# A change to a kernel

A Trainium2 kernel in Tile for eight cores. Each change is traced through the code before it is run; then its result is given, and at the end why.

## The inputs

From the reference program:

~~~python
D_MODEL = 1024
BATCH = 1
SEQ = 256
DEPTH = 2
N_SELF = DEPTH // 2
N_CROSS = DEPTH - N_SELF
N_DENSE = (DEPTH + 1) // 2
N_MOE = DEPTH // 2
CONV_WIDTH = 3
N_HEADS = 16
HEAD_DIM = D_MODEL // N_HEADS
BLOCK_Q = 128
D_FF = 2816
D_FF_EXPERT = 2816
N_EXPERTS = 8
TOP_K = 2
RMS_EPS = 1e-6
kernel_name = "yoco_shortconv_stickbreaking_moe"
_drawn_inputs = setup_float32
def setup_float32(seed: int = 0) -> dict:
    key = jax.random.key(0)
    ks = jax.random.split(key, 16)
    f32 = jnp.float32
    d = D_MODEL
    def nrm(k, shape, fan_in):
        return jax.random.normal(k, shape, f32) * (fan_in ** -0.5)
    def gain(k, shape):
        return 1.0 + 0.02 * jax.random.normal(k, shape, f32)
    return {
        "x": jax.random.normal(ks[0], (BATCH, SEQ, d), f32),
        "g_mix": gain(ks[1], (DEPTH, d)),
        "g_ffn": gain(ks[2], (DEPTH, d)),
        "g_final": gain(ks[3], (d,)),
        "a_w_in": nrm(ks[4], (N_SELF, d, 3 * d), d),
        "a_conv_w": nrm(ks[5], (N_SELF, CONV_WIDTH, d), CONV_WIDTH),
        "a_w_out": nrm(ks[6], (N_SELF, d, d), d),
        "g_kv": gain(ks[7], (d,)),
        "w_kv": nrm(ks[8], (d, 2 * d), d),
        "b_w_q": nrm(ks[9], (N_CROSS, d, d), d),
        "b_w_o": nrm(ks[10], (N_CROSS, d, d), d),
        "ffn_w_gu": nrm(ks[11], (N_DENSE, d, 2 * D_FF), d),
        "ffn_w_down": nrm(ks[12], (N_DENSE, D_FF, d), D_FF),
        "moe_w_router": nrm(ks[13], (N_MOE, d, N_EXPERTS), d),
        "moe_w_gu": nrm(ks[14], (N_MOE, N_EXPERTS, d, 2 * D_FF_EXPERT), d),
        "moe_w_down": nrm(ks[15], (N_MOE, N_EXPERTS, D_FF_EXPERT, d), D_FF_EXPERT),
    }
def setup_float32(seed=0):
    import zlib
    import numpy as np
    out = dict(_drawn_inputs(seed))
    spreads = {}
    factors = {}
    for name, (base, spread) in spreads.items():
        noise = np.random.default_rng([zlib.crc32(name.encode()), seed]).standard_normal(out[name].shape)
        drawn = base * np.exp(spread * noise) if base else spread * noise
        out[name] = __import__('jax').numpy.asarray(drawn.astype(out[name].dtype))
    for name, factor in factors.items():
        out[name] = (out[name] * factor).astype(out[name].dtype)
    return out
def setup_inputs():
    return {k: jnp.asarray(v).astype(jnp.bfloat16) for k, v in setup_float32(0).items()}
~~~

## The kernel

This version passes the check below. Parts that the changes do not touch are left out, as marked.

~~~python
import math
from contextlib import ExitStack
import numpy as np
import concourse.bass as bass
from concourse import mybir
F32 = mybir.dt.float32
BF = mybir.dt.bfloat16
U32 = mybir.dt.uint32
AF = mybir.ActivationFunctionType
ALU = mybir.AluOpType
AX = mybir.AxisListType
CORES = ("core_a", "core_b", "hbm")
G = [list(range(8))]
NEG = -1.0e30
SPC = 16.0
LNEXP = "natural_log_exp_and_others"
def input_shard_spec():
    return {
        "a_w_out": (None, None, CORES),
        "a_conv_w": (None, None, CORES),
        "b_w_q": (None, None, CORES),
        "b_w_o": (None, None, CORES),
        "ffn_w_down": (None, CORES, None),
        "moe_w_router": (None, CORES, None),
        "moe_w_gu": (None, CORES, None, None),
        "moe_w_down": (None, CORES, None, None),
        "g_ffn": (None, CORES),
    }
def kernel(tc, ins, outs):
# ... lines 30 to 47 left out
    ):
        keep = tc.keep_in_program_order
        def table(name):
            tc.keep_in_program_order(nc.scalar.preload_act_table_set(name))
        pid = nc.sync.partition_id()
        bufs = [ap.tile([128, 8, 256], BF, name="recv%d" % i) for i in range(2)]
        strecv = ap.tile([72, 256], F32, name="strecv")
# ... lines 55 to 58 left out
        hops = []
        def half(t, j):
            return t.rearrange("q (i j) -> q j i", j=2)[:, j]
        def psum(name):
            return pp.tile([128, 512], F32, name=name, tag="mm")
        def aux(name):
            return pq.tile([128, 512], F32, name=name, tag="aux", bufs=2)
        stream = []
        def wload(dst, src, ahead=3.3):
# ... lines 68 to 72 left out
            for p, c in reversed(stream):
                if flying + c > ahead:
                    tc.add_manual_dep(d.ins, p.ins.name, sync_dep, reason="pace")
# ... lines 76 to 80 left out
        xt = ap.tile([128, 2, 1024], BF, name="xt", tag="xt")
        nc.sync.dma_start(out=xt[:, 0, :], in_=x[0:128, :])
        nc.scalar.dma_start(out=xt[:, 1, :], in_=x[128:256, :])
        gst = ap.tile([8, 128], BF, name="gst")
        nc.scalar.dma_start(out=gst[:], in_=ins["g_mix"][0].rearrange("(k p) -> k p", p=128))
        gst2 = ap.tile([5, 128], BF, name="gst2")
# ... lines 87 to 89 left out
        onesb = ap.tile([128, 128], BF, name="onesb")
        nc.vector.memset(onesb[:], 1.0)
        ones512 = onesb[:].unsqueeze(1).broadcast_to([128, 4, 128])
        def warm(n):
            d = pq.tile([128, 512], F32, name="warm", tag="warm")
            for _ in range(n):
                tc.keep_in_program_order(
                    nc.tensor.matmul(d[:].rearrange("p (a b) -> p a b", a=4), onesb[:], ones512, start=True, stop=True)
                )
        warm(6)
        win = wp.tile([128, 8, 3, 128], BF, name="win")
# ... lines 101 to 105 left out
        wout = wp.tile([128, 8, 128], BF, name="wout")
        osrc = ins["a_w_out"][0].rearrange("(p k) c -> p k c", p=128)
        wload(wout[:].rearrange("p k c -> p (k c)"), osrc.rearrange("p k c -> p (k c)"))
        wfg = wp.tile([128, 8, 2, 352], BF, name="wfg")
# ... lines 110 to 114 left out
        wfd = wp.tile([128, 3, 1024], BF, name="wfd")
# ... lines 116 to 119 left out
        wkv = wp.tile([128, 8, 2, 128], BF, name="wkv")
        ksrc = ins["w_kv"].rearrange("(p k) (t c) -> p k t c", p=128, t=2)
        wq = wp.tile([128, 8, 128], BF, name="wq")
        qsrc = ins["b_w_q"][0].rearrange("(p k) c -> p k c", p=128)
        wo = wp.tile([128, 8, 128], BF, name="wo")
# ... lines 125 to 131 left out
        mgu = wp.tile([128, 8, 5632], BF, name="mgu")
# ... lines 133 to 140 left out
        mdn = {}
        for g, parts in enumerate(
            ((("md0", 22),), (("md1", 22),), (("win", 12), ("wout", 4), ("wfd", 6)), (("wfd", 6), ("wkv", 8), ("wq", 4), ("wo", 4)))
        ):
            k0 = 0
            for tag, n in parts:
                if (g, tag) == (3, "wfd"):
                    off = 6
                else:
                    off = 0
                    t = wp.tile([128, 12 if tag == "wfd" else n, 256], BF, name="mdn_" + tag, tag=tag)
# ... lines 152 to 163 left out
        def tri(name, dt, fill, keep, base, cm, step, op):
            t = ap.tile([128, 128], dt, name=name)
            nc.gpsimd.memset(t[:], keep)
            nc.gpsimd.affine_select(
                out=t[:], in_=t[:], compare_op=op, fill=fill, base=base, pattern=[[step, 128]], channel_multiplier=cm
            )
            return t
        identb = tri("identb", BF, 0.0, 1.0, 0, 1, -1, ALU.is_equal)
        identf = tri("identf", F32, 0.0, 1.0, 0, 1, -1, ALU.is_equal)
        onesf = ap.tile([128, 128], F32, name="onesf")
        nc.vector.memset(onesf[:], 1.0)
        nones = ap.tile([128, 128], BF, name="nones")
        nc.vector.memset(nones[:], -1.0)
        mean8 = ap.tile([8, 128], F32, name="mean8")
        nc.vector.memset(mean8[:], 1.0 / 1024)
        identz = ap.tile([128, 384], BF, name="identz")
# ... lines 180 to 183 left out
        mask3 = ap.tile([128, 384], BF, name="mask3")
        nc.vector.memset(mask3[:], 0.0)
        utri = tri("utri", BF, 0.0, 1.0, 0, -1, 1, ALU.is_gt)
        iot = ap.tile([128, 256], BF, name="iot")
        nc.gpsimd.iota(iot[:], pattern=[[1, 256]], base=0, channel_multiplier=0, allow_small_or_imprecise_dtypes=True)
        gkq = ap.tile([128, 2, 8], BF, name="gkq")
        wr = ap.tile([128, 8], BF, name="wr")
        gfr = ap.tile([1, 128], BF, name="gfr")
        gfq = ap.tile([32, 1024], BF, name="gfq")
        ecol = ap.tile([128, 1], F32, name="ecol")
        sel = ap.tile([72, 9], F32, name="sel")
# ... lines 195 to 205 left out
        spb = ap.tile([128, 1], F32, name="spb")
        nc.vector.memset(spb[:], math.exp(-SPC))
        eps = ap.tile([128, 1], F32, name="eps")
        nc.vector.memset(eps[:], 1e-6)
        def rstd_of(dst, mean, scale=1.0):
            nc.scalar.activation(dst, mean, AF.Ln, scale=scale, bias=eps[: dst.shape[0], :])
            nc.scalar.activation(dst, dst, AF.Exp, scale=-0.5)
        wl = ap.tile([128, 9], F32, name="wl")
        nc.vector.memset(wl[:], 0.0)
        on9 = ap.tile([128, 9], BF, name="on9")
        nc.vector.memset(on9[:], 0.0)
        nc.vector.memset(on9[:, 8:9], 1.0)
        ssq0 = ap.tile([128, 2], F32, name="ssq0")
        junk = ap.tile([128, 1024], BF, name="junk", tag="ys")
        hT = ap.tile([128, 8, 256], BF, name="hT", tag="b4")
        tps = []
        for j in range(2):
            tp = pp.tile([128, 8, 128], BF, name="tp", tag="mm")
# ... lines 224 to 226 left out
        gps = pq.tile([128, 1024], BF, name="gps", tag="aux", bufs=2)
        nc.tensor.transpose(gps[:, 0:8], gst[:], identb[0:8, 0:8])
        warm(4)
        gv = ap.tile([128, 8], F32, name="gv")
# ... lines 231 to 246 left out
        rs0 = ap.tile([128, 2], F32, name="rs0")
        rstd_of(rs0[:], ssq0[:], 1.0 / 1024)
        dg = ap.tile([128, 2, 128], F32, name="dg", tag="dg")
# ... lines 250 to 252 left out
        for t in range(3):
# ... lines 254 to 257 left out
            if t == 0:
# ... lines 259 to 262 left out
                gps2 = pq.tile([128, 1024], BF, name="gps2", tag="aux", bufs=2)
                nc.tensor.transpose(gps2[:, 0:5], gst2[:], identb[0:5, 0:5])
                gv2 = ap.tile([128, 5], F32, name="gv2")
                nc.scalar.copy(gv2[:], gps2[:, 0:5])
        rbq = ap.tile([128, 256], F32, name="rbq", tag="g1", bufs=2)
        nc.scalar.activation(rbq[:], psb[:, 0:256], AF.Square)
        rb0 = ap.tile([128, 256], F32, name="rb0", tag="rb", bufs=2)
        nc.scalar.copy(rb0[:], psb[:, 0:256])
        t1 = ap.tile([128, 256], F32, name="t1", tag="g1", bufs=2)
        u = ap.tile([128, 258], F32, name="u")
# ... lines 273 to 275 left out
        cv = ap.tile([128, 256], F32, name="cv", tag="u1", bufs=2)
# ... lines 277 to 279 left out
        t3 = ap.tile([128, 256], F32, name="t3", tag="sg", bufs=2)
        nc.vector.tensor_mul(t3[:], pin[2][:, 0:256], rb0[:])
        ym = ap.tile([128, 256], BF, name="ym", tag="mine", bufs=2)
        nc.vector.tensor_mul(ym[:], cv[:], t3[:])
        def send(dst, mine, rows=None, a2a=False, perm=False):
            sem = free_sems.pop(0)
            if perm:
                kw = dict(repeat="R (a b) f -> S (R a) b f", sizes={"b": 8})
            elif a2a:
                kw = dict(rearrange="R p S f -> S p R f")
            elif rows:
                kw = dict(repeat="R p f -> S (R p) f")
            else:
                kw = dict(repeat="R p f -> S p R f")
            cc.remote_dma_broadcast_einops(dst, mine, remote_sem=sem, **kw)
            return sem, dst
        def land(*sent):
            for sem, dst in sent:
                cc.wait_inc(sem, 16, acquire=[dst])
        def recv():
            hops.append(0)
            return bufs[len(hops) % 2]
        def stat_row(name, xT):
            sq = ap.tile([128, 256], BF, name="sq", tag="sq")
            nc.scalar.activation(sq[:], xT, AF.Square)
            p = aux("pst")
            nc.tensor.matmul(p[0:1, 0:256], onesb[:, 0:1], sq[:], start=True, stop=True)
            st = ap.tile([9, 256], F32, name=name, tag="st", bufs=2)[0:1, :]
            nc.scalar.copy(st, p[0:1, 0:256])
            return st
        def bcast_rstd(name, lhsT, st):
            p = aux("pbc")
            nc.tensor.matmul(p[:, 0:256], lhsT, st, start=True, stop=True)
            rb = ap.tile([128, 256], F32, name=name, tag="rb", bufs=2)
            rstd_of(rb[:], p[:, 0:256])
            return rb
# ... lines 316 to 318 left out
        sent = send(yall[:], ym[:], perm=True)
        p = psum("po")
        pid_p = nc.tensor.partition_id()
        for j in range(2):
            nc.tensor.matmul(
# ... lines 324 to 326 left out
                start=(j == 0),
                stop=False,
            )
        warm(12)
        land(sent)
        for k in range(8):
            nc.tensor.matmul(p[:, 0:256], wout[:, k, :], yall[:, k, :], start=False, stop=(k == 7))
        x1g = ap.tile([128, 256], BF, name="x1g", tag="mine", bufs=2)
        nc.vector.tensor_scalar_mul(x1g[:], p[:, 0:256], gv2[:, 3:4])
        h1, s1 = recv(), strecv[0:8, :]
        sent = send(h1[:], x1g[:])
        warm(3)
        st1 = stat_row("st1", p[:, 0:256])
        x1T = ap.tile([128, 256], F32, name="x1T", tag="xT", bufs=2)
        x1i = nc.vector.tensor_copy(x1T[:], p[:, 0:256])
        sent_st = send(s1, st1, 1)
        warm(6)
        land(sent, sent_st)
        with tc.issue_after(x1i.ins):
            e16 = ap.tile([128, 16], F32, name="e16")
            nc.vector.tensor_reduce(e16[:], identf[:].rearrange("p (r m) -> p m r", r=8), AX.X, ALU.add)
            selj = ap.tile([128, 2, 32], BF, name="selj")
            nc.gpsimd.memset(selj[:], 0.0)
            for j in range(2):
                nc.vector.tensor_copy(selj[:, j, :].rearrange("q (p i) -> q i p", i=2)[:, j], e16[:])
            rmask = ap.tile([128, 8], F32, name="rmask")
            nc.vector.tensor_scalar(rmask[:], iot[:, 0:8], ecol[:], None, ALU.is_equal)
        aT = ap.tile([128, 3, 256], BF, name="aT", tag="aT")
        for m in range(3):
            c0, c1 = m * 128, min(352, m * 128 + 128)
            w = c1 - c0
            pg = psum("pg")
            for k in range(8):
                nc.tensor.matmul(pg[:w, 0:256], wfg[:, k, 0, c0:c1], h1[:, k, :], start=(k == 0), stop=(k == 7))
            pu = psum("pu")
            for k in range(8):
                nc.tensor.matmul(pu[:w, 0:256], wfg[:, k, 1, c0:c1], h1[:, k, :], start=(k == 0), stop=(k == 7))
# ... lines 364 to 366 left out
            g1 = ap.tile([128, 256], F32, name="g1", tag="g1", bufs=2)
            sg = ap.tile([128, 256], F32, name="sg", tag="sg", bufs=2)
            u1 = ap.tile([128, 256], F32, name="u1", tag="u1", bufs=2)
# ... lines 370 to 373 left out
        dpart = ap.tile([128, 8, 256], BF, name="dpart", tag="b4")
        for m2 in range(4):
            p = psum("pd")
            for i in range(2):
                m = m2 * 2 + i
                for k in range(3):
                    w = 96 if k == 2 else 128
                    nc.tensor.matmul(
                        p[:, i * 256 : (i + 1) * 256],
# ... lines 383 to 386 left out
                    )
            dst = dpart[:, 2 * m2 : 2 * m2 + 2, :].rearrange("p a b -> p (a b)")
            if m2 % 2 == 0:
                nc.vector.tensor_copy(dst, p[:])
            elif m2 == 3:
                nc.vector.tensor_copy(dst[:, 0:224], p[:, 0:224])
                nc.scalar.copy(dst[:, 224:512], p[:, 224:512])
            else:
                nc.scalar.copy(dst, p[:])
        table(LNEXP)
        dall = recv()
        sent = send(dall[:], dpart[:], a2a=True)
        warm(9)
        gkf = ap.tile([128, 2, 8], F32, name="gkf")
        keep(nc.vector.tensor_scalar_mul(gkf[:, 0], gkq[:, 0], 1.0))
# ... lines 402 to 405 left out
        keep(nc.vector.tensor_scalar_mul(wl[:, 0:8], wr[:], gv2[:, 4:5]))
        p = psum("px2")
        nc.tensor.matmul(p[:, 0:256], identf[:], x1T[:], start=True, stop=False)
        land(sent)
        for k in range(8):
            nc.tensor.matmul(p[:, 0:256], identb[:], dall[:, k, :], start=False, stop=(k == 7))
        x2b = ap.tile([128, 256], BF, name="x2b", tag="mine", bufs=2)
        nc.vector.tensor_copy(x2b[:], p[:, 0:256])
        h2, s2 = recv(), strecv[0:8, :]
        sent = send(h2[:], x2b[:], perm=True)
        warm(3)
        st2 = stat_row("st2", p[:, 0:256])
        x2T = ap.tile([128, 256], F32, name="x2T", tag="xT", bufs=2)
        nc.vector.tensor_copy(x2T[:], p[:, 0:256])
        sent_st = send(s2, st2, 1)
        pgf = aux("pgf")
        nc.tensor.matmul(pgf[:, 0:128], onesb[0:1, :], gfr[:], start=True, stop=True)
        gf1 = ap.tile([128, 128], BF, name="gf1")
        nc.scalar.copy(gf1[:], pgf[:, 0:128])
        warm(4)
        land(sent, sent_st)
        za = [psum("z0"), psum("z1")]
        for z in za:
            nc.tensor.matmul(z[:, 0:384], identb[:], mask3[:], start=True, stop=False)
        pk = psum("pk")
        for k in range(8):
            nc.tensor.matmul(pk[:, 0:256], wkv[:, k, 0, :], h2[:, k, :], start=(k == 0), stop=(k == 7))
        rb2 = bcast_rstd("rb2", mean8[:], s2)
        kT = ap.tile([128, 256], BF, name="kT")
        nc.vector.tensor_mul(kT[:], pk[:, 0:256], rb2[:])
        pqr = psum("pqr")
        for k in range(8):
            nc.tensor.matmul(pqr[:, 0:256], wq[:, k, :], h2[:, k, :], start=(k == 0), stop=(k == 7))
        qT = ap.tile([128, 256], BF, name="qT")
        nc.vector.tensor_mul(qT[:], pqr[:, 0:256], rb2[:])
        for h in range(2):
            sl = slice(h * 64, h * 64 + 64)
            z = za[h]
            nc.tensor.matmul(z[:, 0:256], kT[sl, 0:128], qT[sl, :], start=False, stop=False)
            zl = nc.tensor.matmul(z[:, 256:384], kT[sl, 128:256], qT[sl, 128:256], start=False, stop=True)
        ptk = aux("ptk")
        for j in range(2):
            nc.tensor.matmul(
                ptk[:, j : j + 1], s2[:, j * 128 : (j + 1) * 128], mean8[:, 0:1], start=True, stop=True
            )
        pv = psum("pv")
        with tc.issue_after(zl.ins):
            for j in range(2):
                for k in range(8):
# ... lines 455 to 460 left out
                    )
            warm(3)
        sps = []
        for h in range(2):
            ab = ap.tile([128, 384], F32, name="ab", tag="ab", bufs=2)
            nc.vector.tensor_scalar_min(ab[:], za[h][:, 0:384], SPC)
            sps.append(ab)
        for ab in sps:
            keep(nc.scalar.activation(ab[:], ab[:], AF.Exp))
        for ab in sps:
            keep(nc.scalar.activation(ab[:], ab[:], AF.Ln, scale=math.exp(-SPC), bias=spb[:]))
        rt2 = ap.tile([128, 2], F32, name="rt2")
        rstd_of(rt2[:], ptk[:, 0:2])
        for h in range(2):
            sp = ap.tile([128, 384], BF, name="sp", tag="sp", bufs=2)
            nc.vector.scalar_tensor_tensor(sp[:], za[h][:, 0:384], SPC, sps[h][:], ALU.max, ALU.add)
            sps[h] = sp
        vv = ap.tile([128, 2, 128], BF, name="vv")
        for j in range(2):
            nc.vector.tensor_scalar_mul(vv[:, j, :], pv[:, j * 128 : (j + 1) * 128], rt2[:, j : j + 1])
        po = [aux("poh"), aux("poh")]
        omine = ap.tile([128, 256], BF, name="omine", tag="mine", bufs=2)
        ats = []
        for h in range(2):
            z, sp = za[h], sps[h]
            nc.tensor.matmul(z[:, 0:256], ntri[:], sp[:, 0:256], start=False, stop=True, skip_group_check=True)
            nc.tensor.matmul(z[:, 128:256], nones[:], sp[:, 256:384], start=False, stop=True, skip_group_check=True)
            nc.tensor.matmul(z[:, 256:384], ntri[:], sp[:, 256:384], start=False, stop=True, skip_group_check=True)
            at = ap.tile([128, 384], BF, name="at", tag="at", bufs=2)
            nc.scalar.activation(at[:], z[:, 0:384], AF.Exp)
            ats.append(at)
        for h in range(2):
            sl = slice(h * 64, h * 64 + 64)
            nc.tensor.matmul(po[0][sl, 0:128], vv[:, 0, sl], ats[h][:, 0:128], start=True, stop=True)
            nc.tensor.matmul(po[1][sl, 0:128], vv[:, 0, sl], ats[h][:, 128:256], start=True, stop=False)
            pol = nc.tensor.matmul(po[1][sl, 0:128], vv[:, 1, sl], ats[h][:, 256:384], start=False, stop=True)
        nc.scalar.copy(omine[:, 0:128], po[0][:, 0:128])
        nc.vector.tensor_copy(omine[:, 128:256], po[1][:, 0:128])
        oall = recv()
        sent = send(oall[:], omine[:], perm=True)
        p = psum("pwo")
        nc.tensor.matmul(p[:, 0:256], identf[:], x2T[:], start=True, stop=False)
        pt = [psum("pwt") for _ in range(2)]
        for j in range(2):
            nc.tensor.matmul(pt[j][:, 0:128], half(x2T[:], j), identf[:], start=True, stop=False)
        with tc.issue_after(pol.ins):
            warm(10)
        land(sent)
        for k in range(8):
            nc.tensor.matmul(p[:, 0:256], wo[:, k, :], oall[:, k, :], start=False, stop=(k == 7))
        x3T = ap.tile([128, 256], F32, name="x3T", tag="sg", bufs=2)
        nc.vector.tensor_copy(x3T[:], p[:, 0:256])
        sq3 = ap.tile([128, 256], BF, name="sq3", tag="sq")
        nc.scalar.activation(sq3[:], p[:, 0:256], AF.Square)
        pl = aux("pl")
        for j in range(2):
            for k in range(8):
                keep(nc.tensor.matmul(pt[j][:, 0:128], half(oall[:, k], j), wo[:, k, :], start=False, stop=(k == 7)))
            if j == 0:
                keep(nc.tensor.matmul(pl[0:9, 0:256], wl[:], x3T[:], start=True, stop=False))
        x3g = ap.tile([128, 2, 128], BF, name="x3g", tag="mine", bufs=2)
        x3t = ap.tile([128, 256], F32, name="x3t")
        for j in range(2):
            nc.vector.tensor_mul(x3g[:, j, :], pt[j][:, 0:128], gf1[:])
        nc.tensor.matmul(pl[0:9, 0:256], on9[:], sq3[:], start=False, stop=True)
        st3 = ap.tile([9, 256], F32, name="st3", tag="st", bufs=2)
        st3i = nc.scalar.copy(st3[:], pl[0:9, 0:256])
        for j in range(2):
            with tc.issue_after(st3i.ins):
                nc.scalar.copy(x3t[:, j * 128 : (j + 1) * 128], pt[j][:, 0:128])
        x3m = ap.tile([128, 4, 2, 2, 128], BF, name="x3m", tag="x3m")
        for r in range(8):
            nc.gpsimd.tensor_scalar(
                x3m[:, r // 2, :, r % 2, :],
                x3t[:].rearrange("p (j d) -> p j d", j=2),
# ... lines 536 to 541 left out
        sent = send(h3[:], x3g[:].rearrange("p j d -> p (j d)"))
        warm(7)
        land(sent_st, sent)
        pr = aux("pr")
        for j in range(2):
            nc.tensor.matmul(pr[:, j * 16 : j * 16 + 9], half(s3, j), sel_l, start=True, stop=True)
        warm(4)
        m8 = ap.tile([128, 2, 8], F32, name="m8")
        i8 = ap.tile([128, 2, 8], U32, name="i8")
        for j in range(2):
            nc.vector.max(m8[:, j, :], pr[:, j * 16 : j * 16 + 8])
        for j in range(2):
            nc.vector.max_index(i8[:, j, :], m8[:, j, :], pr[:, j * 16 : j * 16 + 8])
        rt3 = ap.tile([128, 2], F32, name="rt3")
        rstd_of(rt3[:], pr[:, 0:32].rearrange("p (j e) -> p j e", j=2)[:, :, 8])
        eq = ap.tile([128, 2, 2], F32, name="eq")
        nc.vector.tensor_scalar(eq[:], i8[:, :, 0:2], ecol[:], None, ALU.is_equal)
        selb = ap.tile([128, 2], BF, name="selb")
        nc.vector.tensor_add(selb[:], eq[:, :, 0], eq[:, :, 1])
        ppos = aux("ppos")
        nc.tensor.matmul(ppos[:, 2:3], onesb[:], selb[:, 0:1], start=True, stop=False)
        nc.tensor.matmul(ppos[:, 2:3], onesb[:], selb[:, 1:2], start=False, stop=True)
        nc.tensor.matmul(ppos[:, 0:1], utri[:], selb[:, 0:1], start=True, stop=True)
        nc.tensor.matmul(ppos[:, 1:2], utri[:], selb[:, 1:2], start=True, stop=False)
        nc.tensor.matmul(ppos[:, 1:2], onesb[:], selb[:, 0:1], start=False, stop=True)
        warm(4)
        cnti = ap.tile([1, 2], mybir.dt.int32, name="cnti")
        nc.vector.tensor_scalar(cnti[:, 0:1], ppos[0:1, 2:3], 64.0, None, ALU.max)
        n_pe = nc.tensor.value_load(cnti[0:1, 0:1], min_val=64, max_val=256)
        sr = [nc.tensor.shape_register(i) for i in range(3)]
        ms = [nc.tensor.move_shape([sr[0]], [[(1, n_pe)]])]
        n_ac = nc.scalar.value_load(cnti[0:1, 0:1], min_val=64, max_val=256)
        sra = [nc.scalar.shape_register(i) for i in range(3)]
        past = (n_ac - 1) >> 7
        msa = [
            nc.scalar.move_shape([sra[0]], [[(1, n_ac), (256, 2)]]),
            nc.scalar.move_shape([sra[1]], [[(1, past * 127 + 1), (128, 2)]]),
            nc.scalar.move_shape([sra[2]], [[(1, past * 255 + 1)]]),
        ]
        rsel = ap.tile([128, 2], F32, name="rsel")
        nc.vector.tensor_mul(rsel[:], rt3[:], selb[:])
        Pm = ap.tile([128, 2, 256], BF, name="Pm", tag="ab", bufs=2)
        for j in range(2):
            pm = nc.vector.tensor_scalar(
                Pm[:, j, :], iot[:], ppos[:, j : j + 1], rsel[:, j : j + 1], ALU.is_equal, ALU.mult
            )
        with tc.issue_after(pm.ins):
            n_dv = nc.vector.value_load(cnti[0:1, 0:1], min_val=64, max_val=256)
            srd = [nc.vector.shape_register(i) for i in range(2)]
            msd = nc.vector.move_shape(srd, [[(1, n_dv)], [(1, n_dv), (256, 2)]])
        def dcopy(i, out, in_):
            d = nc.vector.tensor_copy(out.shape_from_register(srd[i]), in_.shape_from_register(srd[i]))
            tc.add_manual_dep(d.ins, msd.ins.name, nosync, reason="shape")
            return d
        def dact(out, in_, func, i=0):
            d = nc.scalar.activation(out.shape_from_register(sra[i]), in_.shape_from_register(sra[i]), func)
            tc.add_manual_dep(d.ins, msa[i].ins.name, nosync, reason="shape")
            return d
        def dmm(i, out, lhsT, rhs, **kw):
            d = nc.tensor.matmul(out.shape_from_register(sr[i]), lhsT, rhs.shape_from_register(sr[i]), **kw)
            tc.add_manual_dep(d.ins, ms[i].ins.name, nosync, reason="shape")
            return d
        hs = ap.tile([128, 8, 256], BF, name="hs", tag="xt")
        for r2 in range(4):
            pgt = psum("pgt")
            for r in range(2):
                for j in range(2):
                    dmm(
                        0,
                        pgt[:, r * 256 : (r + 1) * 256],
                        h3[:, r2 * 2 + r, j * 128 : (j + 1) * 128],
                        Pm[:, j, :],
                        start=(j == 0),
                        stop=(j == 1),
                    )
            dst = hs[:, r2 * 2 : r2 * 2 + 2, :].rearrange("p a b -> p (a b)")
            if r2 % 2 == 0:
                hsv = dcopy(1, dst, pgt[:])
            else:
                hsa = dact(dst, pgt[:], AF.Copy)
        with tc.issue_after(hsv.ins), tc.issue_after(hsa.ins):
            pos = ap.tile([128, 2], F32, name="pos")
            nc.vector.tensor_copy(pos[:], ppos[:, 0:2])
            dd = ap.tile([128, 2], F32, name="dd")
            nc.vector.tensor_sub(dd[:], m8[:, :, 1], m8[:, :, 0])
            nc.vector.tensor_mul(dd[:], dd[:], rt3[:])
            ex = ap.tile([128, 2], F32, name="ex")
            nc.scalar.activation(ex[:], dd[:], AF.Exp)
            w1 = ap.tile([128, 2], F32, name="w1")
            nc.vector.tensor_scalar_add(w1[:], ex[:], 1.0)
            nc.vector.reciprocal(w1[:], w1[:])
            w2 = ap.tile([128, 2], F32, name="w2")
            nc.vector.tensor_mul(w2[:], ex[:], w1[:])
            gate = ap.tile([128, 2], F32, name="gate")
# ... lines 636 to 638 left out
            PG = ap.tile([128, 2, 256], BF, name="PG", tag="ab", bufs=2)
# ... lines 640 to 644 left out
        ea = wp.tile([128, 22, 256], BF, name="ea", tag="wfg")
        sgs, ups = [], []
        for i in range(2):
            sgs.append(ap.tile([128, 512], BF, name="sgm", tag="sg", bufs=2))
            ups.append(ap.tile([128, 512], BF, name="upm", tag="g1", bufs=2))
            keep(nc.gpsimd.memset(sgs[i][:], 0.0))
            keep(nc.gpsimd.memset(ups[i][:], 0.0))
        for mm in range(0, 22, 2):
            pg = psum("pg")
            pu = psum("pu")
            for i in range(2):
                m = mm + i
                for p, o in ((pg, 0), (pu, 2816)):
                    for k in range(8):
                        last = dmm(
                            0,
                            p[:, i * 256 : (i + 1) * 256],
                            mgu[:, k, o + m * 128 : o + (m + 1) * 128],
                            hs[:, k, :],
                            start=(k == 0),
                            stop=(k == 7),
                        )
            sg, up = sgs[mm // 2 % 2], ups[mm // 2 % 2]
            dact(sg[:], pg[:], AF.Silu)
            dcopy(1, up[:], pu[:])
            nc.vector.tensor_mul(ea[:, mm : mm + 2, :].rearrange("p a b -> p (a b)"), up[:], sg[:])
        with tc.issue_after(last.ins):
            past_pe = (n_pe - 1) >> 7
            ms.append(nc.tensor.move_shape([sr[1]], [[(1, past_pe * 255 + 1)]]))
            ms.append(nc.tensor.move_shape([sr[2]], [[(1, past_pe * 127 + 1)]]))
        PGT = ap.tile([128, 2, 256], BF, name="PGT")
        table(LNEXP)
        yT = ap.tile([128, 8, 256], BF, name="yT", tag="b4")
        keep(nc.gpsimd.memset(yT[:], 0.0))
        ys = ap.tile([128, 2, 1024], BF, name="ys", tag="ys")
        yp = ap.tile([128, 4, 512], BF, name="yp", tag="xt")
        KT = 18
        py = {}
        def down(g, k0, k1, end=22):
            for k in range(k0, k1):
                for i in range(2):
                    db = g * 2 + i
                    if k == 0:
                        py[db] = psum("py")
                    keep(
                        dmm(
                            0,
                            py[db][:, 0:256],
                            mdn[g, k][:, i * 128 : i * 128 + 128],
                            ea[:, k, :],
                            start=(k == 0),
                            stop=(k == end - 1),
                        )
                    )
                    if k == end - 1:
                        dcopy(0, yT[:, db, :], py[db][:, 0:256])
        def turn(g):
            tp = pq.tile([128, 2, 128], BF, name="tpy", tag="aux", bufs=2)
            tq = pq.tile([128, 2, 128], F32, name="tqy", tag="aux", bufs=2)
            for i in range(2):
                keep(nc.tensor.transpose(tp[:, i, :], yT[:, g * 2 + i, 0:128], identb[:]))
            for i in range(2):
                keep(dmm(2, tq[:, i, :], yT[:, g * 2 + i, 128:256], identb[:], start=True, stop=True))
            gs = slice(g * 256, g * 256 + 256)
            nc.vector.tensor_copy(ys[:, 0, gs], tp[:].rearrange("p a b -> p (a b)"))
            dact(ys[:, 1, gs], tq[:].rearrange("p a b -> p (a b)"), AF.Copy, 1)
        def turn_gates():
            pgT = pq.tile([128, 1024], BF, name="pgT", tag="warm")
            for h in range(2):
                for j in range(2):
                    keep(
                        nc.tensor.transpose(
                            pgT[:, h * 256 + j * 128 : h * 256 + (j + 1) * 128],
                            PG[:, j, h * 128 : (h + 1) * 128],
                            identb[:],
                        )
                    )
            nc.scalar.copy(PGT[:].rearrange("p a b -> p (a b)"), pgT[:, 0:512])
        def open3():
            ps = []
            for j in range(2):
                p = psum("pc")[:, 0:256]
                keep(nc.tensor.matmul(p, identb[:], x3m[:, 3, j].rearrange("p h c -> p (h c)"), start=True, stop=True))
                ps.append(p)
            return ps
        def combine(g, parts=None):
            gs = slice(g * 256, g * 256 + 256)
            if g < 3:
                whole = psum("pc")
                parts = [whole[:, 0:256], whole[:, 256:512]]
            for j in range(2):
                p = parts[j]
                ts = slice(j * 128, j * 128 + 128)
                keep(
                    nc.tensor.matmul(p, PGT[:, 0, ts], ys[:, 0, gs], start=(g < 3), stop=True, skip_group_check=True)
                )
                keep(dmm(1, p, PGT[:, 1, ts], ys[:, 1, gs], start=False, stop=True, skip_group_check=True))
            if g == 3:
                nc.vector.tensor_copy(yp[:, g, 0:256], parts[0])
                nc.scalar.copy(yp[:, g, 256:512], parts[1])
            else:
                nc.vector.tensor_tensor(yp[:, g, :], whole[:], x3m[:, g].rearrange("p j h c -> p (j h c)"), ALU.add)
        tick = ap.tile([1, 1], F32, name="tick")
        yr = recv()[:].rearrange("p a b -> p (a b)")
        sent = []
        def deliver(g0, g1, behind=None):
            dst = yr[:, g0 * 512 : g1 * 512]
            sem = free_sems.pop(0)
            src = yp[:, g0:g1, :].rearrange("p g f -> p (g f)")
            with ExitStack() as after:
                if behind is not None:
                    gate_op = keep(nc.gpsimd.memset(tick[:], 0.0))
                    tc.add_manual_dep(gate_op.ins, behind.ins.name, sync_dep, reason="order")
                    after.enter_context(tc.issue_after(gate_op.ins))
                cc.remote_dma_broadcast_einops(dst, src, remote_sem=sem, rearrange="R (S p) f -> S (R p) f")
            sent.append((sem, dst))
        eat = []
        eg = ap.tile([128, 22 - KT, 256], BF, name="eg")
        def turn_acts():
            tpe = pq.tile([128, 2, 128 * (22 - KT)], BF, name="tpe", tag="warm")
            for h in range(2):
                for k in range(KT, 22):
                    o = (k - KT) * 128
                    keep(nc.tensor.transpose(tpe[:, h, o : o + 128], ea[:, k, h * 128 : (h + 1) * 128], identb[:]))
            for h in range(2):
                t = ap.tile([128, 128 * (22 - KT)], BF, name="eat", tag="ab", bufs=2)
                (nc.scalar.copy if h else nc.vector.tensor_copy)(t[:], tpe[:, h])
                eat.append(t)
        def gather_acts():
            for m in range(0, 22 - KT, 2):
                pe = psum("pe")
                for i in range(2):
                    o = (m + i) * 128
                    p = pe[:, i * 256 : i * 256 + 256]
                    keep(
                        nc.tensor.matmul(
                            p, eat[0][:, o : o + 128], PGT[:, 0, :], start=True, stop=True, skip_group_check=True
                        )
                    )
                    keep(
                        dmm(
                            1, p, eat[1][:, o : o + 128], PGT[:, 1, :], start=False, stop=True, skip_group_check=True
                        )
                    )
                (nc.scalar.copy if m else nc.vector.tensor_copy)(
                    eg[:, m : m + 2, :].rearrange("p a b -> p (a b)"), pe[:]
                )
        def down_tokens(k0, k1, parts):
            for k in range(k0, k1):
                for j in range(2):
                    keep(
                        nc.tensor.matmul(
                            parts[j],
                            eg[:, k - KT, j * 128 : (j + 1) * 128],
                            mdn[3, k],
                            start=False,
                            stop=True,
                            skip_group_check=True,
                        )
                    )
        down(0, 0, 22)
        down(1, 0, 6)
        turn_gates()
        down(1, 6, 8)
        turn(0)
        down(1, 8, 16)
        combine(0)
        down(1, 16, 22)
        down(2, 0, 8)
        turn(1)
        turn_acts()
        down(2, 8, 16)
        combine(1)
        deliver(0, 2, stream[-5][0])
        gather_acts()
        down(2, 16, 22)
        down(3, 0, 8, KT)
        turn(2)
        down(3, 8, 14, KT)
        combine(2)
        deliver(2, 3)
        down(3, 14, KT, KT)
        last_parts = open3()
        down_tokens(KT, 20, last_parts)
        turn(3)
        down_tokens(20, 22, last_parts)
        combine(3, last_parts)
        deliver(3, 4)
        ssq = ap.tile([32, 3], F32, name="ssq")
        junk4 = ap.tile([32, 512], BF, name="junk4", tag="g1", bufs=2)
        xq = ap.tile([32, 1024], F32, name="xq", tag="x3m")
        px = [psum("px4")]
        def gather(g):
            b, o = (px[0], g * 256) if g < 2 else (px[g - 1], 0)
            for j in range(2):
                c = g * 512 + j * 256
                keep(
                    nc.tensor.matmul(
                        b[0:32, o : o + 256], selj[:, j, :], yr[:, c : c + 256], start=(j == 0), stop=(j == 1)
                    )
                )
        def scaled(i, o, n):
            keep(nc.scalar.activation(junk4[:, 0:n], px[i][0:32, 0:n], AF.Square, accum_out=ssq[:, i : i + 1]))
            keep(nc.vector.tensor_mul(xq[:, o : o + n], px[i][0:32, 0:n], gfq[:, o : o + n]))
        land(sent[0])
        gather(0)
        gather(1)
        px += [psum("px4") for _ in range(2)]
        scaled(0, 0, 512)
        land(sent[1])
        gather(2)
        keep(nc.scalar.activation(junk4[:, 0:256], px[1][0:32, 0:256], AF.Square, accum_out=ssq[:, 1:2]))
        base = ap.tile([32, 1], F32, name="base")
        keep(nc.vector.tensor_add(base[:], ssq[:, 0:1], ssq[:, 1:2]))
        keep(nc.vector.tensor_scalar(base[:], base[:], 1.0 / 1024, 1e-6, ALU.mult, ALU.add))
        keep(nc.vector.tensor_mul(xq[:, 512:768], px[1][0:32, 0:256], gfq[:, 512:768]))
        warm(1)
        land(sent[2])
        gather(3)
        scaled(2, 768, 256)
        rf = ap.tile([32, 1], F32, name="rf")
        nc.scalar.activation(rf[:], ssq[:, 2:3], AF.Ln, scale=1.0 / 1024, bias=base[:])
        nc.scalar.activation(rf[:], rf[:], AF.Exp, scale=-0.5)
        ob = ap.tile([32, 1024], BF, name="ob", tag="b4")
        fr = recv()
        sf = []
        for g in range(4):
            gs = slice(g * 256, g * 256 + 256)
            keep(nc.vector.tensor_scalar_mul(ob[:, gs], xq[:, gs], rf[:]))
            sf.append(send(fr[g * 32 : g * 32 + 32], ob[:, gs]))
        for g in range(4):
            land(sf[g])
            (nc.scalar if g % 2 else nc.sync).dma_start(
                out=out[0].rearrange("(r t) (g c) -> g t r c", t=32, c=256)[g], in_=fr[g * 32 : g * 32 + 32]
            )
~~~

## The check

Each version is built for the chip and then run in the instruction-level simulator with its race detector on. The run must end, and the outputs must be finite and agree with the reference within bounds. A version can fail by a data race, a semaphore race, a deadlock, NaN or inf, wrong values, a read of memory that it has not written, or a refusal by the build. The simulator fills memory that was never written with NaN and refuses most reads of bytes that still belong to an earlier tile. Tile gives a tile its slot at its first write; tiles of one tag take their slots in the order in which the code first writes them, while other ready work may be reordered; a deadlock over slots is found when the kernel is built.

## Change 1, to the kernel above

~~~diff
--- before.py
+++ after.py
@@ -568,15 +568,16 @@
         cnti = ap.tile([1, 2], mybir.dt.int32, name="cnti")
         nc.vector.tensor_scalar(cnti[:, 0:1], ppos[0:1, 2:3], 64.0, None, ALU.max)
         n_pe = nc.tensor.value_load(cnti[0:1, 0:1], min_val=64, max_val=256)
-        sr = [nc.tensor.shape_register(i) for i in range(3)]
+        sr = [nc.tensor.shape_register(i) for i in range(4)]
         ms = [nc.tensor.move_shape([sr[0]], [[(1, n_pe)]])]
         n_ac = nc.scalar.value_load(cnti[0:1, 0:1], min_val=64, max_val=256)
-        sra = [nc.scalar.shape_register(i) for i in range(3)]
+        sra = [nc.scalar.shape_register(i) for i in range(4)]
         past = (n_ac - 1) >> 7
         msa = [
             nc.scalar.move_shape([sra[0]], [[(1, n_ac), (256, 2)]]),
             nc.scalar.move_shape([sra[1]], [[(1, past * 127 + 1), (128, 2)]]),
             nc.scalar.move_shape([sra[2]], [[(1, past * 255 + 1)]]),
+            nc.scalar.move_shape([sra[3]], [[(1, past * 127 + 1)]]),
         ]
         rsel = ap.tile([128, 2], F32, name="rsel")
         nc.vector.tensor_mul(rsel[:], rt3[:], selb[:])
@@ -672,13 +673,15 @@
             past_pe = (n_pe - 1) >> 7
             ms.append(nc.tensor.move_shape([sr[1]], [[(1, past_pe * 255 + 1)]]))
             ms.append(nc.tensor.move_shape([sr[2]], [[(1, past_pe * 127 + 1)]]))
+            many = (n_pe + 186) >> 8
+            ms.append(nc.tensor.move_shape([sr[3]], [[(1, 128 - many * 127)]]))
         PGT = ap.tile([128, 2, 256], BF, name="PGT")
         table(LNEXP)
         yT = ap.tile([128, 8, 256], BF, name="yT", tag="b4")
         keep(nc.gpsimd.memset(yT[:], 0.0))
         ys = ap.tile([128, 2, 1024], BF, name="ys", tag="ys")
         yp = ap.tile([128, 4, 512], BF, name="yp", tag="xt")
-        KT = 18
+        KS, KT = 16, 20
         py = {}
         def down(g, k0, k1, end=22):
             for k in range(k0, k1):
@@ -758,50 +761,81 @@
                     after.enter_context(tc.issue_after(gate_op.ins))
                 cc.remote_dma_broadcast_einops(dst, src, remote_sem=sem, rearrange="R (S p) f -> S (R p) f")
             sent.append((sem, dst))
-        eat = []
-        eg = ap.tile([128, 22 - KT, 256], BF, name="eg")
-        def turn_acts():
-            tpe = pq.tile([128, 2, 128 * (22 - KT)], BF, name="tpe", tag="warm")
-            for h in range(2):
-                for k in range(KT, 22):
-                    o = (k - KT) * 128
-                    keep(nc.tensor.transpose(tpe[:, h, o : o + 128], ea[:, k, h * 128 : (h + 1) * 128], identb[:]))
-            for h in range(2):
-                t = ap.tile([128, 128 * (22 - KT)], BF, name="eat", tag="ab", bufs=2)
-                (nc.scalar.copy if h else nc.vector.tensor_copy)(t[:], tpe[:, h])
-                eat.append(t)
-        def gather_acts():
-            for m in range(0, 22 - KT, 2):
-                pe = psum("pe")
+        def down_slots(k0, k1):
+            for k in range(k0, k1):
                 for i in range(2):
-                    o = (m + i) * 128
-                    p = pe[:, i * 256 : i * 256 + 256]
+                    cs = slice(i * 128, i * 128 + 128)
                     keep(
                         nc.tensor.matmul(
-                            p, eat[0][:, o : o + 128], PGT[:, 0, :], start=True, stop=True, skip_group_check=True
+                            rows3[i][:, 0:128],
+                            ea[:, k, 0:128],
+                            mdn[3, k][:, cs],
+                            start=(k == KS),
+                            stop=True,
+                            skip_group_check=True,
                         )
                     )
                     keep(
                         dmm(
-                            1, p, eat[1][:, o : o + 128], PGT[:, 1, :], start=False, stop=True, skip_group_check=True
-                        )
-                    )
-                (nc.scalar.copy if m else nc.vector.tensor_copy)(
-                    eg[:, m : m + 2, :].rearrange("p a b -> p (a b)"), pe[:]
-                )
-        def down_tokens(k0, k1, parts):
-            for k in range(k0, k1):
-                for j in range(2):
-                    keep(
-                        nc.tensor.matmul(
-                            parts[j],
-                            eg[:, k - KT, j * 128 : (j + 1) * 128],
-                            mdn[3, k],
+                            2,
+                            rows3[i][:, 128:256],
+                            ea[:, k, 128:256],
+                            mdn[3, k][:, cs],
                             start=False,
                             stop=True,
                             skip_group_check=True,
                         )
                     )
+        def turn_last():
+            for i in range(2):
+                for h in range(2):
+                    hs_ = slice(h * 128, h * 128 + 128)
+                    args = rows3[i][:, hs_], yT[:, 6 + i, hs_], identb[:]
+                    kw = dict(start=False, stop=True, skip_group_check=True)
+                    keep(dmm(2, *args, **kw) if h else nc.tensor.matmul(*args, **kw))
+        def rows_out():
+            for h in range(2):
+                for i in range(2):
+                    dst = ys[:, h, 768 + i * 128 : 896 + i * 128]
+                    src = rows3[i][:, h * 128 : h * 128 + 128]
+                    if h:
+                        dact(dst, src, AF.Copy, 3)
+                    else:
+                        (nc.scalar.copy if i else nc.vector.tensor_copy)(dst, src)
+        eat = []
+        eg = ap.tile([128, 2, 256], BF, name="eg")
+        def turn_acts():
+            tpe = pq.tile([128, 2, 128], BF, name="tpe", tag="aux", bufs=2)
+            tqe = pq.tile([128, 2, 128], F32, name="tqe", tag="aux", bufs=2)
+            for k in range(2):
+                keep(nc.tensor.transpose(tpe[:, k, :], ea[:, KT + k, 0:128], identb[:]))
+            for k in range(2):
+                keep(dmm(2, tqe[:, k, :], ea[:, KT + k, 128:256], identb[:], start=True, stop=True))
+            for h in range(2):
+                eat.append(ap.tile([128, 256], BF, name="eat", tag="ab", bufs=2))
+            keep(nc.gpsimd.memset(eat[1][:], 0.0))
+            nc.vector.tensor_copy(eat[0][:], tpe[:].rearrange("p k f -> p (k f)"))
+            dact(eat[1][:], tqe[:].rearrange("p k f -> p (k f)"), AF.Copy, 1)
+        def gather_acts():
+            pe = psum("pe")
+            for i in range(2):
+                p = pe[:, i * 256 : i * 256 + 256]
+                cs = slice(i * 128, i * 128 + 128)
+                kw = dict(stop=True, skip_group_check=True)
+                keep(nc.tensor.matmul(p, eat[0][:, cs], PGT[:, 0, :], start=True, **kw))
+                keep(dmm(1, p, eat[1][:, cs], PGT[:, 1, :], start=False, **kw))
+            nc.scalar.copy(eg[:].rearrange("p a b -> p (a b)"), pe[:])
+        def down_tokens(k, parts):
+            for j in range(2):
+                lhs = eg[:, k - KT, j * 128 : (j + 1) * 128]
+                keep(nc.tensor.matmul(parts[j], lhs, mdn[3, k], start=False, stop=True, skip_group_check=True))
+        idle = pq.tile([128, 512], F32, name="idle", tag="warm")
+        def brisk():
+            keep(dmm(3, idle[:, 0:128], onesb[:], onesb[:], start=True, stop=True))
+        def down_brisk(g, k0, k1, end=22):
+            for k in range(k0, k1, 2):
+                down(g, k, k + 2, end)
+                brisk()
         down(0, 0, 22)
         down(1, 0, 6)
         turn_gates()
@@ -817,17 +851,20 @@
         combine(1)
         deliver(0, 2, stream[-5][0])
         gather_acts()
-        down(2, 16, 22)
-        down(3, 0, 8, KT)
+        down_brisk(2, 16, 22)
+        down_brisk(3, 0, 8, KS)
         turn(2)
-        down(3, 8, 14, KT)
+        down_brisk(3, 8, 14, KS)
         combine(2)
         deliver(2, 3)
-        down(3, 14, KT, KT)
+        down_brisk(3, 14, KS, KS)
         last_parts = open3()
-        down_tokens(KT, 20, last_parts)
-        turn(3)
-        down_tokens(20, 22, last_parts)
+        rows3 = [aux("rows3") for _ in range(2)]
+        down_slots(KS, KT)
+        turn_last()
+        rows_out()
+        for k in range(KT, 22):
+            down_tokens(k, last_parts)
         combine(3, last_parts)
         deliver(3, 4)
         ssq = ap.tile([32, 3], F32, name="ssq")
~~~

### Trace

1. Hunks in order.
 - Shape registers go from 3 to 4 on TensorE and on ScalarE. `msa[3]` holds `past * 127 + 1`.
 - `ms[3]` holds `128 - many * 127`. `KT = 18` becomes `KS, KT = 16, 20`.
 - `down_slots`, `turn_last` and `rows_out` are new. They use two `aux` banks named `rows3`, and write `ys[:, :, 768:1024]`.
 - `turn_acts` and `gather_acts` shrink to k = 20, 21. Their PSUM moves from tag `warm` to `aux`, and `eg` is halved.
 - `idle` (tag `warm`) receives the matmuls of `brisk`.
 - The call sequence drops `turn(3)` and inserts the new helpers.

2. Are the register values right, and does each index meet its own move? `many = (n_pe + 186) >> 8`: n_pe = 64 gives 250 >> 8 = 0, 69 gives 255 >> 8 = 0, 70 gives 1, and 256 gives 442 >> 8 = 1. So `sr[3]` is 128 or 1, never 0. The list `ms` grows in the order sr[0], sr[1], sr[2], sr[3], so `tc.add_manual_dep(d.ins, ms[i].ins.name, ...)` with i = 3 meets the right move. `msa[3]` is the fourth entry and gives 128 or 1. Whether the builder accepts an integer minus a register expression, or a fourth shape register, is not shown, and the Trainium skill does not say. No printed line speaks against either.

3. Does the k range of output group 3 cover 0..21 exactly once? `down_brisk(3, 0, 8, KS)`, `(3, 8, 14, KS)` and `(3, 14, KS, KS)` step by 2 and end exactly at 8, 14 and 16. At k = 15, `k == end - 1` fires `dcopy(0, yT[:, db, :], ...)`. `down_slots(KS, KT)` takes 16..19, and `down_tokens` takes 20 and 21 with `eg[:, k - KT, ...]` indices 0 and 1. Coverage is complete. Group 2 keeps `end=22` through the default.

4. Do the first writes into `rows3` accumulate on stale data? For i = 0, k = 16, the matmul on `rows3[0][:, 0:128]` has `start=(k == KS)` true. The PSUM page of the Trainium skill states that this clears the written bits of the whole 2 KiB bank on the quadrants written. The output has 128 partitions, so all four quadrants are cleared. The next `dmm(2, rows3[i][:, 128:256], ..., start=False)` meets clear bits and overwrites. At k = 17 both halves add, and nothing sets `start` again. i = 1 is a different tile and bank. `turn_last` adds with `start=False`. The order holds because matmuls start and complete in program order on TensorE, and `keep` fixes that order.

5. Are the operands oriented properly? `ea[:, k, 0:128]` as lhsT is [ff, slot] and `mdn[3, k][:, cs]` is [ff, 128 features], so the output is [slot, feature]. In `turn_last`, lhsT `yT[:, 6 + i, hs_]` is [feature, slot] and the right side is the identity, which gives [slot, feature] again. The blocks 6 and 7 are `g * 2 + i` for g = 3. `rows_out` writes `768 + i * 128 : 896 + i * 128`, the same columns that `combine(3)` reads as `gs`. Layouts agree.

6. What happens with n <= 128, where only one column is active? `sr[2]` is 1, so `rows3[i]` gets only column 128 in its second half. `dact(dst, src, AF.Copy, 3)` then reads one column, which is column 128, and writes `ys[:, 1, 768]` and `ys[:, 1, 896]`. `combine` uses `dmm(1, p, PGT[:, 1, ts], ys[:, 1, gs], ...)` with `past_pe * 255 + 1` = 1 column, so it reads only `ys[:, 1, 768]`, which is written. With n > 128 all 128 columns are written twice over and 256 read. No unwritten byte is read either way.

7. Are unused slots finite? `ups` and `sgs` are zeroed whole, and the product `ea[:, mm : mm + 2, :]` is written at full width, so the slots past n are zero. `yT` is zeroed as well before `dcopy(0, ...)`. `down_slots` and `turn_last` therefore read finite values on every slot.

8. `turn_acts`: `tqe` receives `dmm(2, tqe[:, k, :], ea[:, KT + k, 128:256], identb[:], start=True)`. The second start clears bits only, and the data of k = 0 stays. `dact(..., 1)` reads columns 0 and 128 for n <= 128, exactly the two written. `eat[1]` is first zeroed by GpSimd in SBUF, which is legal, and Tile orders the ScalarE copy behind it. `gather_acts` reads all 128 columns per k of `eat[1]` as lhsT; every one is written. Its two `start=True` matmuls share bank `pe`, but the i = 0 pair is finished before the i = 1 start clears bits.

9. Can the slots deadlock? Tag `ab` has two slots. Their previous holders are `Pm`, last read in the hs gather, and `PG`, last read in `turn_gates`; both precede `turn_acts` on TensorE. `eat[1]` is written first and takes a slot whose readers are already queued earlier. Tag `aux`: `tp`, `tq` of `turn(1)` are drained by copies that depend only on those matmuls, then `tpe`, `tqe`, then `turn(2)`, then the two `rows3`. Each wait is on earlier work. Nothing in `down_slots` needs a third `aux` slot.

10. `idle`: `tile()` is called before `turn_gates`, but the first write is in `down_brisk(2, 16, 22)`, after `pgT` was written. `pgT` is freed by `nc.scalar.copy(PGT...)`, whose result `combine(0)` has already used on TensorE. The last `brisk` precedes `warm(1)`, so its release has no cycle. Repeated writes come from one engine in order, and `idle` is never read. `onesb` is written early.

11. The `mm` tag: in `gather_acts` the live tiles include `py[4]`, `py[5]`, and one `pe`; later come one `pc` in `combine(2)` beside `py[6]`, `py[7]`, and two `pc` in `open3` after `py[6]`, `py[7]`, which their `dcopy` drains. The demand does not grow over the removed loop of two `pe` tiles. SBUF: `eg` shrinks.

12. PSUM collisions: in `rows_out`, VectorE reads `rows3[0]` columns 0:128 while ScalarE later reads its columns 128:256. That is the same bank, and the skill makes even read against read an error. Tile's bank-level tracking serializes two engines on one bank of a tensor, so this pair is ordered. The TensorE writes before are ordered by the same tracking.

13. Late-bound names: `rows3` is assigned before `down_slots`, `turn_last` and `rows_out` are called, and `last_parts` before `down_tokens`. The accumulation into `last_parts` begins with `open3`'s start matmul in each bank. `combine(3)` adds with `start=(g < 3)` false, then copies out. `deliver` and its semaphores are unchanged.

14. Weighing: no fault followed from the printed lines. The remaining doubt is builder acceptance of the fourth register and the reversed subtraction. The riskiest new access is the first `start=False` write to `rows3[i][:, 128:256]`; it is closed by `start=(k == KS)` on the same bank just before. The forecast is that the version passes.

Verdict before the run: it passes the check (chance of passing: 83 in 100).

### Result

The version passed the check.

## Why change 1 passed

A near version deadlocked:

~~~text
concourse.bass_interp.DeadlockException: Deadlock detected!
Tile eat_1652 (needed by I-1655, InstTensorCopy from kernel.py::817) is waiting for a slot of tag 'ab' of pool 'a' (bufs=2); all of that tag's slots are held by Pm_981, eat_1653.
If the tiles on a line above must be live at the same time, raise bufs= for their tag or give some of them another tag.
Core 0, ins I-1682, InstMatmult from kernel.py::825 deadlocked waiting for instruction I-1655, InstTensorCopy from kernel.py::817 to complete in instruction I-1682
Core 0, ins I-1683, InstMatmult from kernel.py::602 deadlocked waiting for instruction I-1682, InstMatmult from kernel.py::825 to start in instruction I-1683
[cut]
~~~

From that version to this one:

~~~diff
--- before.py
+++ after.py
@@ -674,6 +674,6 @@
             ms.append(nc.tensor.move_shape([sr[1]], [[(1, past_pe * 255 + 1)]]))
             ms.append(nc.tensor.move_shape([sr[2]], [[(1, past_pe * 127 + 1)]]))
-            many = (n_pe + 176) >> 8
-            ms.append(nc.tensor.move_shape([sr[3]], [[(1, 161 - many * 160)]]))
+            many = (n_pe + 186) >> 8
+            ms.append(nc.tensor.move_shape([sr[3]], [[(1, 128 - many * 127)]]))
         PGT = ap.tile([128, 2, 256], BF, name="PGT")
         table(LNEXP)
@@ -782,5 +782,5 @@
                             ea[:, k, 128:256],
                             mdn[3, k][:, cs],
-                            start=(k == KS),
+                            start=False,
                             stop=True,
                             skip_group_check=True,
@@ -830,7 +830,7 @@
                 lhs = eg[:, k - KT, j * 128 : (j + 1) * 128]
                 keep(nc.tensor.matmul(parts[j], lhs, mdn[3, k], start=False, stop=True, skip_group_check=True))
+        idle = pq.tile([128, 512], F32, name="idle", tag="warm")
         def brisk():
-            d = pq.tile([128, 512], F32, name="brisk", tag="warm")
-            keep(dmm(3, d[:, 0:161], onesb[:], Pm[:, 0, 0:161], start=True, stop=True))
+            keep(dmm(3, idle[:, 0:128], onesb[:], onesb[:], start=True, stop=True))
         def down_brisk(g, k0, k1, end=22):
             for k in range(k0, k1, 2):
~~~

The place that could most easily have broken is tag `ab` with `bufs=2`. Its tiles include `Pm`, `PG` and the two `eat` tiles. By the stated slot rule an `eat` tile takes its slot at its first write in `turn_acts`, so both earlier holders must have had their last read ahead of that.

`PG` is last read in `turn_gates`. `Pm` is last read by the `pgt` matmuls, because `brisk` now reads `onesb[:]`, a tile not in that tag: `keep(dmm(3, idle[:, 0:128], onesb[:], onesb[:], ...))`.

The near version read `Pm[:, 0, 0:161]` in `brisk`, which runs after `gather_acts`. Its message names the result: `eat_1652` waits while the slots are held by `Pm_981` and `eat_1653`. Line 817 is the copy into `eat[0]`, so `eat_1653` is `eat[1]`, whose memset is written first. The copy I-1655 cannot start, so matmul I-1682 from line 825, the one in `gather_acts` that reads `eat[0]`, cannot either. The later `brisk` that would free `Pm` follows I-1682 on TensorE in program order. That is a cycle.

The changed read removes it. The one `idle` tile is also safe: it is first written after `pgT` has been drained.

The trace in hindsight. Step 9 decided it: `Pm` is "last read in the hs gather", which holds only because `brisk` reads `onesb`; step 10 mentions that `onesb` is written early but does not connect the two. One statement is false, without effect on the verdict: step 1 says that the PSUM of both `turn_acts` and `gather_acts` moves from `warm` to `aux`, but only that of `turn_acts` does; `pe` in `gather_acts` is on tag `mm` before and after, as step 11 has it. Steps 9 and 11 rest partly on left-out lines: the `PG` build and the `bufs` of the pool behind tag `mm`. The pass settles for the build the fourth shape register and `128 - many * 127`, and that the slots of `ab`, `aux`, `warm` and `mm` suffice. It says nothing about the chip.

To carry over. When filler instructions are added late in a kernel, check that each operand's tag is not needed by a later tile before the filler runs: a late read of an old tile keeps its slot, and with `bufs=2` can close a cycle.
